# A change to a kernel

A Trainium2 kernel in Tile. Each change is traced through the code before it is run; then its result is given, and at the end why.

## The inputs

From the reference program:

~~~python
D_MODEL = 1024
BATCH = 1
SEQ = 256
DEPTH = 2
GRID_W = 64
CTX_LEN = 256
Q_BLOCK = 128
ROPE_BASE = 10000.0
EPS = 1e-6
MLA_HEADS = 8
MLA_NOPE = 64
MLA_ROPE = 32
MLA_QK = MLA_NOPE + MLA_ROPE
MLA_V = 64
MLA_Q_RANK = 384
MLA_KV_RANK = 256
GQA_HEADS = 8
GQA_KV_HEADS = 2
GQA_GROUP = GQA_HEADS // GQA_KV_HEADS
GQA_DIM = 64
FOUR_GROUPS = 4
FOUR_GROUP_DIM = 128
FOUR_WIDTH = FOUR_GROUPS * FOUR_GROUP_DIM
D_FF = 2816
CONV_W = 3
N_BRANCH = 3
KV_COLS = MLA_KV_RANK + MLA_ROPE + 2 * GQA_KV_HEADS * GQA_DIM
Q_COLS = MLA_Q_RANK + GQA_HEADS * GQA_DIM
FOUR_START = KV_COLS + Q_COLS
GATE_START = FOUR_START + FOUR_WIDTH
IN_COLS = GATE_START + N_BRANCH * D_MODEL
N_MIXERS = 3
D_HEAD = 64
ROT_DIM = D_HEAD // 4
ROPE_THETA = 500000.0
PLE_DIM = 256
RMS_EPS = 1e-6
NEG_INF = -1e30
N_NORMS = 8
A_PAIRS = ((128, 1), (512, 4), (2048, 16))
A_HEADS = 8
A_BLOCK = 64
B_HEADS = 16
B_KV_HEADS = 4
B_RADIUS = 128
B_BLOCK = 128
C_HEADS = 16
NA_ROWS = 8
NA_COLS = 16
NA_QC = 16
def setup_inputs(seed=0):
    out = dict(first_inputs(seed))
    for name, value in second_inputs(seed + 1).items():
        if name != "x":
            out[name + "_2"] = value
    return out
def setup_inputs(seed=0):
    import zlib
    import numpy as np
    out = dict(_drawn_inputs(seed))
    spreads = {}
    factors = {'g_norm1': 8.0,
     'g_norm2': 5.304,
     'g_cq': 8.0,
     'g_ckv': 8.0,
     'g_qn_mla': 8.0,
     'g_kn_mla': 8.0,
     'g_qn_gqa': 8.0,
     'g_kn_gqa': 8.0,
     'conv_b': 6.952,
     'b_sink_2': 8.0,
     'norm_g_2': 8.0}
    for name, (base, spread) in spreads.items():
        noise = np.random.default_rng([zlib.crc32(name.encode()), seed]).standard_normal(out[name].shape)
        drawn = base * np.exp(spread * noise) if base else spread * noise
        out[name] = __import__('jax').numpy.asarray(drawn.astype(out[name].dtype))
    for name, factor in factors.items():
        out[name] = (out[name] * factor).astype(out[name].dtype)
    return out
~~~

## The kernel

This version passes the check below. Parts that the changes do not touch are left out, as marked.

~~~python
from contextlib import ExitStack
import numpy as np
import concourse.bass as bass
import concourse.tile as tile
from concourse import mybir
from concourse._compat import with_exitstack
F32 = mybir.dt.float32
F32R = mybir.dt.float32r
ACTF = mybir.ActivationFunctionType
ALU = mybir.AluOpType
AXX = mybir.AxisListType.X
PSUM = bass.MemoryType.PSUM
D = 1024
KD = 8
SEQ = 256
DFF = 2816
FT = 22
EPS = 1e-6
KV_COLS = 544
GQ0 = 928
FOUR0 = 1440
GATE0 = 1952
CH = 1024
MARK = None
def mk(nc, label):
    if MARK is not None:
        MARK.append((label, nc.get_next_instruction_name()))
def f32(ap):
    return ap.bitcast(F32)
@with_exitstack
def block_kernel(ctx: ExitStack, tc: tile.TileContext, a: dict, out: bass.AP, dump=None):
    nc = tc.nc
    act, dve, pool, pe = nc.scalar, nc.vector, nc.gpsimd, nc.tensor
    const = ctx.enter_context(tc.tile_pool(name="const", bufs=1))
    wraw = ctx.enter_context(tc.tile_pool(name="wraw", bufs=4))
    wsp = ctx.enter_context(tc.tile_pool(name="wsp", bufs=4))
    b1 = ExitStack()
    st = ctx.enter_context(tc.tile_pool(name="st", bufs=6))
    macc = b1.enter_context(tc.tile_pool(name="macc", bufs=1))
    xtp = b1.enter_context(tc.tile_pool(name="xtp", bufs=1))
    pmm = ctx.enter_context(tc.tile_pool(name="pmm", bufs=6, space=PSUM))
    ptp = ctx.enter_context(tc.tile_pool(name="ptp", bufs=2, space=PSUM))
    def mmt():
        return pmm.tile([128, 512], F32, tag="mm", name="mm")
    def tpt():
        return ptp.tile([128, 512], F32, tag="tp", name="tp")
    axt, mdt = mmt, mmt
    def stat(n=1):
        return st.tile([128, n], F32, tag=f"s{n}", name=f"s{n}")
    ident = const.tile([128, 128], F32, name="ident")
    nc.sync.dma_start(out=ident, in_=a["k_ident"])
    ones = const.tile([128, 128], F32, name="ones")
    dve.memset(ones, 1.0)
    mhalf = const.tile([128, 16], F32, name="mhalf")
    dve.memset(mhalf, -0.5)
    def rows_to_cols(name, srcs):
        n = sum(s.shape[0] for s in srcs)
        r = wraw.tile([128, CH], F32, tag="raw", name="raw")
        at = 0
        for s in srcs:
            nc.sync.dma_start(out=r[at:at + s.shape[0], :128], in_=s)
            at += s.shape[0]
        return n, r
    def cols_from(name, n, r):
        p = tpt()
        pe.transpose(p[:, :n], r[:n, :128], ident[:n, :n])
        c = const.tile([128, n], F32, name=name)
        dve.tensor_copy(c, p[:, :n])
        return c
    def r128(ap):
        return ap.rearrange("a (k p) -> (a k) p", p=128)
# ... lines 72 to 74 left out
    def split(hdst, ldst, src):
        act.copy(hdst, src)
        dve.tensor_tensor(ldst, src, f32(hdst), op=ALU.subtract)
    wsps = [wsp]
    def load(w, k0, nk, c0, n):
        raw = wraw.tile([128, CH], F32, tag="raw", name="raw")
# ... lines 81 to 86 left out
        h = wp.tile([128, CH], F32R, tag="wh", name="wh")
        lo = wp.tile([128, CH], F32R, tag="wl", name="wl")
# ... lines 89 to 92 left out
    def mm3(o, lhs, rhs, start, stop):
        pe.matmul(o, lhs[0], rhs[0], start=start, stop=False)
        pe.matmul(o, lhs[0], rhs[1], start=False, stop=False)
        pe.matmul(o, lhs[1], rhs[0], start=False, stop=stop)
    def rstd_of(ssq, n, mult, eps, dst=None):
        r = stat(n) if dst is None else dst
        pool.tensor_scalar(r, ssq, mult, eps, op0=ALU.mult, op1=ALU.add)
        pool.tensor_tensor(r, r, mhalf[:, :n], op=ALU.pow)
        return r
    def tok_rstd(src, junk):
        q = stat()
        act.activation(junk, src, ACTF.Square, accum_out=q)
        return rstd_of(q, 1, 1.0 / D, EPS)
    def to_xT_plain(xn, dst, j):
        for half in range(2):
            p = tpt()
            pv = p.rearrange("p (k c) -> p k c", k=4)
            for k in range(4):
                kk = half * 4 + k
                pe.transpose(pv[:, k, :], xn[:, kk * 128:(kk + 1) * 128], ident)
            sl = (slice(None), slice(half * 4, half * 4 + 4), slice(j * 128, j * 128 + 128))
            act.copy(dst[0][sl], pv)
            dve.tensor_tensor(dst[1][sl], pv, f32(dst[0][sl]), op=ALU.subtract)
    def norm_row(wk, src, g, dst, j):
        xn = wk.tile([128, D], F32, tag="xn", name="xn")
        rs = tok_rstd(src, xn)
        dve.scalar_tensor_tensor(xn, src, rs, g, op0=ALU.mult, op1=ALU.mult)
        to_xT_plain(xn, dst, j)
    def norm_mod(wk, src, A, sh, dst, j):
        xn = wk.tile([128, D], F32, tag="xn", name="xn")
        rs = tok_rstd(src, xn)
        dve.tensor_scalar(xn, src, rs, None, op0=ALU.mult)
        for half in range(2):
            p = tpt()
            pv = p.rearrange("p (k c) -> p k c", k=4)
            xg = wk.tile([128, 4, 128], F32, tag="xg", name="xg")
# ... lines 129 to 138 left out
    xbig = [xtp.tile([128, 2 * KD * SEQ], F32R, name=f"xT{i}") for i in "hl"]
    xslot = [0]
    def new_xT(ng):
        if ng == 2:
            return tuple(b.rearrange("p (k t) -> p k t", k=KD) for b in xbig)
        xslot[0] ^= 1
        at = xslot[0] * KD * SEQ
        return tuple(b[:, at:at + KD * SEQ].rearrange("p (k t) -> p k t", k=KD) for b in xbig)
    def grp(pair, i):
        return tuple(p[:, :, i * SEQ:(i + 1) * SEQ] for p in pair)
    def tk(pair, k, j):
        return (pair[0][:, k, j * 128:j * 128 + 128], pair[1][:, k, j * 128:j * 128 + 128])
    def proj_tok(w, c0, n, xs, kts, evac, pre=()):
        nk = CH // n
        ps = [mmt() for _ in xs]
        for k0 in range(0, kts, nk):
            m = min(nk, kts - k0)
            wp = pre.pop(0) if pre else load(w, k0, m, c0, n)
            for p, (pair, j) in zip(ps, xs):
                for k in range(m):
                    mm3(p[:, :n], tk(pair, k0 + k, j), (wp[0][:, k], wp[1][:, k]),
                        k0 + k == 0, k0 + k == kts - 1)
        for i, p in enumerate(ps):
            evac(i, p)
    def bcast_rows(wk, cols, scale, dst):
        for half in range(2):
            p = tpt()
            for k in range(4):
                dg = wk.tile([128, 128], F32, tag="dg", name="dg")
                dve.tensor_scalar(dg, ident, cols[:, half * 4 + k:half * 4 + k + 1], None, op0=ALU.mult)
                pe.matmul(p[:, k * 128:(k + 1) * 128], ones, dg, start=True, stop=True)
            act.activation(dst[:, half * 512:half * 512 + 512], p, ACTF.Copy, scale=scale)
    mcols = [const.tile([128, 48, 2], F32, name=f"mcols{l}") for l in range(2)]
    def mod_rows(sp, cT32, sel, c):
        ps = mdt()
        for k2 in range(4):
            raw = sp.tile([128, 2, 512], F32, tag="mraw", name="mraw")
# ... lines 176 to 181 left out
        row = sp.tile([128, 512], F32, tag="mrow", name="mrow")
# ... lines 183 to 189 left out
    def mod_step(eng, acc, raw, k, s):
        col = cT[:, s, k:k + 1]
        if k == 0:
            eng.tensor_scalar(acc, raw, col, 0.0, op0=ALU.mult, op1=ALU.add)
        else:
            eng.scalar_tensor_tensor(acc, raw, col, acc, op0=ALU.mult, op1=ALU.add)
    def mod_finish(l, accs, f0, nf):
        ps = mdt()
        for i, (s, acc) in enumerate(accs):
            for f in range(nf):
                pe.matmul(ps[:, i * nf + f:i * nf + f + 1], acc[:, f * 128:(f + 1) * 128], ones[:, 0:1],
                          start=True, stop=True)
        for i, (s, acc) in enumerate(accs):
            dve.tensor_tensor(mcols[l][:, f0:f0 + nf, s], ps[:, i * nf:(i + 1) * nf], bmod[:, l, f0:f0 + nf], op=ALU.add)
    def mod_pieces(l, c, vecs):
        accs = []
        def piece(k2):
            raw = wraw.tile([128, CH], F32, tag="raw", name="raw").rearrange("p (k c) -> p k c", k=2)
            nc.sync.dma_start(out=raw, in_=a["w_mod"][l, k2 * 256:(k2 + 1) * 256, c * 512:(c + 1) * 512].rearrange(
                "(k p) c -> p k c", p=128))
            if k2 == 0:
                accs.extend((s, macc.tile([128, 512], F32, tag=f"acc{s}", name="acc")) for s in vecs)
            for k in range(2):
                for s, acc in accs:
                    mod_step(dve, acc, raw[:, k], 2 * k2 + k, s)
            if k2 == 3:
                mod_finish(l, accs, c * 4, 4)
# ... lines 217 to 219 left out
    def tick():
        bg_rate[1] += 1
        if bg and bg_rate[1] % bg_rate[0] == 0:
            bg.pop(0)()
    def flush():
        while bg:
            bg.pop(0)()
    def mod_scale(l, sc0, gn, s, name):
        A = const.tile([128, 8], F32, name=name)
        dve.scalar_tensor_tensor(A, mcols[l][:, sc0:sc0 + 8, s], 1.0, gn[:, l, :], op0=ALU.add, op1=ALU.mult)
        return A
    def brow(pl, name, src, n, q=pool, **kw):
        t = pl.tile([128, n], F32, name=name, **kw)
        q.dma_start(out=t, in_=src[None, :].to_broadcast([128, n]))
        return t
    def ld(pl, name, src, shape, q=pool):
        t = pl.tile(shape, F32, name=name)
        q.dma_start(out=t, in_=src)
        return t
    def small(kv, l):
# ... lines 240 to 245 left out
        def col(name, srcs):
            t = kv.tile([128, 1], F32, name=name)
            at = 0
            for v in srcs:
                n = v.shape[0]
                nc.sync.dma_start(out=t[at:at + n, :], in_=v[:, None])
                at += n
            return t
# ... lines 254 to 257 left out
        r["cq1"] = kv.tile([128, 1], F32, name="cq1")
# ... lines 259 to 263 left out
        def tab(name, rt, g, half):
            w = 2 * half
            t = kv.tile([128, 2, 2 * w], F32, name=name)
            for z, o, src in ((0, 0, 0), (1, 0, half), (1, half, 0)):
                n = w if z == 0 else half
                sl = (slice(None), slice(None), slice(z * w + o, z * w + o + n))
                pool.tensor_tensor(t[sl], rt[sl], g[:, None, src:src + n].to_broadcast([128, 2, n]), op=ALU.mult)
            return t
# ... lines 272 to 275 left out
    rows0 = at0.enter_context(tc.tile_pool(name="rows0", bufs=1))
    mk(nc, 'mods0a')
    x0 = tuple(b.rearrange("p (k t) -> p k t", k=KD) for b in xbig)
    with tc.tile_pool(name="nrm0", bufs=4) as nw, tc.tile_pool(name="start", bufs=8) as sp:
        cT32 = sp.tile([128, 8, 32], F32, name="cT32", bufs=1)
        dve.memset(cT32, 0.0)
        dve.tensor_copy(cT32[:, :, 0:2], cT.rearrange("p s k -> p k s"))
        sel = sp.tile([128, 32], F32, name="sel", bufs=1)
        dve.tensor_reduce(sel, ident.rearrange("p (q r) -> p r q", q=4), axis=AXX, op=ALU.add)
        xnT = nw.tile([128, KD, 2 * SEQ], F32, name="xnT", bufs=1)
        def tok_in(i):
            s = nw.tile([128, D], F32, tag="xin", name="xin")
            nc.sync.dma_start(out=s, in_=[a["ctx"][0], a["x"][0]][i // 2][(i % 2) * 128:(i % 2) * 128 + 128, :])
            xn = nw.tile([128, D], F32, tag="xn", name="xn", bufs=2)
# ... lines 290 to 308 left out
        A1 = [sp.tile([128, 8], F32, name=f"A1{g}", bufs=1) for g in range(2)]
        def apply(half):
            ks = slice(half * 4, half * 4 + 4)
            for g in range(2):
                dve.scalar_tensor_tensor(A1[g][:, ks], mcols[0][:, 8 + half * 4:12 + half * 4, 1 - g], 1.0, gn1[:, 0, ks],
                                         op0=ALU.add, op1=ALU.mult)
            for k in range(half * 4, half * 4 + 4):
                for g in range(2):
                    sl = (slice(None), k, slice(g * SEQ, g * SEQ + SEQ))
                    xg = sp.tile([128, SEQ], F32, tag="xg", name="xg")
                    act.activation(xg, xnT[sl], ACTF.Identity, scale=A1[g][:, k:k + 1], bias=mcols[0][:, k, 1 - g:2 - g])
                    dve.tensor_copy(x0[0][sl], xg)
                    dve.tensor_tensor(x0[1][sl], xg, f32(x0[0][sl]), op=ALU.subtract)
# ... lines 322 to 333 left out
        apply(1)
    mk(nc, 'consts')
    ctx_res = ExitStack()
    def rope(wk, v, H, half, tab, d0):
        w = 2 * half
        t1 = wk.tile([128, 512], F32, tag="rp", name="rp1")[:, :H * w].rearrange("p (h d) -> p h d", h=H)
        t2 = wk.tile([128, 512], F32, tag="rp", name="rp2")[:, :H * w].rearrange("p (h d) -> p h d", h=H)
        src = v[:, :, d0:d0 + w]
        cc, ss = tab[:, 0:w], tab[:, w:2 * w]
        dve.tensor_tensor(t1, src, cc[:, None, :].to_broadcast([128, H, w]), op=ALU.mult)
        dve.tensor_tensor(t2[:, :, :half], v[:, :, d0 + half:d0 + w],
                          ss[:, None, :half].to_broadcast([128, H, half]), op=ALU.mult)
        dve.tensor_tensor(t2[:, :, half:], v[:, :, d0:d0 + half],
                          ss[:, None, half:].to_broadcast([128, H, half]), op=ALU.mult)
        dve.tensor_tensor(src, t1, t2, op=ALU.add)
    def power(dst, src, add, n):
        pool.tensor_scalar(dst, src, 1.0, add, op0=ALU.mult, op1=ALU.add)
        pool.tensor_tensor(dst, dst, mhalf[:, :n], op=ALU.pow)
    flip = [0]
    def evac_any(dst, src, scale=None):
        flip[0] ^= 1
        if flip[0]:
            if scale is None:
                act.copy(dst, src)
            else:
                act.activation(dst, src, ACTF.Copy, scale=scale)
        elif scale is None:
            dve.tensor_copy(dst, src)
        else:
            dve.tensor_scalar(dst, src, scale, None, op0=ALU.mult)
    def transposed(dst_of, blocks, rows, scale=None):
        for i0 in range(0, len(blocks), 4):
            n = min(4, len(blocks) - i0)
            p = tpt()
            pv = p.rearrange("p (k c) -> p k c", k=4)
            for i in range(n):
                pe.transpose(pv[:rows, i, :], blocks[i0 + i], ident)
            evac_any(dst_of(i0, n), pv[:rows, :n, :], scale)
    def pipe(units):
        live = []
        for u in units:
            for g in list(live):
                if next(g, "end") == "end":
                    live.remove(g)
            next(u)
            live.append(u)
            yield
        while live:
            for g in list(live):
                if next(g, "end") == "end":
                    live.remove(g)
            yield
    def pipe_new(units):
        live = []
        for u in units:
            next(u)
            for g in list(live):
                if next(g, "end") == "end":
                    live.remove(g)
            live.append(u)
            yield
        for g in live:
            for _ in g:
                yield
    def attn_units(wk, npr, nk, q_of, k_of, v_of, r_of, dst_of):
        def unit(pr, qt, pts):
            heads = (2 * pr, 2 * pr + 1)
            n = nk * 128
            ss = []
            for h in heads:
                s = mmt()
                pe.matmul(s[:, :n], q_of(h, qt), k_of(h), start=True, stop=True)
                ss.append(s)
            yield
            ps = []
            for h, s in zip(heads, ss):
                nm = stat()
                dve.tensor_reduce(nm, s[:, :n], axis=AXX, op=ALU.max, negate=True)
                dve.tensor_tensor(nm, nm, r_of(h, qt), op=ALU.mult)
                p = wk.tile([128, 768], F32, tag="p", name="p")
                sm = stat()
                act.activation(p[:, :n], s[:, :n], ACTF.Exp, scale=r_of(h, qt), bias=nm, accum_out=sm)
                ps.append((p, sm))
            yield
            if qt == 0:
                pts.extend(wk.tile([128, 4, SEQ], F32, tag="t6", name="pt") for _ in heads)
            for e, (p, sm) in enumerate(ps):
                rc = stat()
                dve.reciprocal(rc, sm)
                dve.tensor_scalar(p[:, :n], p[:, :n], rc, None, op0=ALU.mult)
                transposed(lambda i0, m: pts[e][:, i0:i0 + m, qt * 128:qt * 128 + 128],
                           [p[:, i * 128:(i + 1) * 128] for i in range(nk)], 128)
            if qt == 1:
                yield
                av = axt()
                for kt in range(nk):
                    for e, h in enumerate(heads):
                        pe.matmul(av[e * 64:(e + 1) * 64, :SEQ], v_of(h, kt), pts[e][:, kt, :],
                                  start=kt == 0, stop=kt == nk - 1)
                evac_any(dst_of(pr), av[:, :SEQ])
        out = []
        for pr in range(npr):
            pts = []
            out += [unit(pr, qt, pts) for qt in range(2)]
        return out
    def layer(l, res, qgroups):
        ng = len(qgroups)
        w_in = a["w_in"][l]
        src_in = [a["ctx"][0], a["x"][0]]
        xA = new_xT(2)
        xT = [grp(xA, 0), grp(xA, 1)]
        xq = tuple(p[:, :, qgroups[0] * SEQ:] for p in xA)
        T = ng * SEQ
        at, sm = (at0, small0) if l == 0 else (ExitStack(), None)
        if l == 1:
            mk(nc, f'norm1 l{l}')
            sm = small(at.enter_context(tc.tile_pool(name=f"rows{l}", bufs=1)), l)
            with tc.tile_pool(name=f"nrm{l}", bufs=2) as nw:
                for g in range(2):
                    A = mod_scale(l, 8, gn1, 1 - g, f"A1{l}{g}")
# ... lines 454 to 457 left out
        with ExitStack() as es:
            oes = ExitStack()
            osk = oes.enter_context(tc.tile_pool(name=f"osk{l}", bufs=1, side="right"))
            oT = [{g: osk.tile([128, 4, SEQ], F32, name=f"oT{b}{g}") for g in qgroups} for b in range(3)]
            with at:
                wk = at.enter_context(tc.tile_pool(name=f"atw{l}", bufs=2))
                wp4 = at.enter_context(tc.tile_pool(name=f"atw4{l}", bufs=4))
                kv = at.enter_context(tc.tile_pool(name=f"kv{l}", bufs=1))
                class WK:
                    def tile(self, shape, dt, tag, name):
                        return (wp4 if tag in ("t6", "p") else wk).tile(shape, dt, tag=tag, name=name)
                wq = WK()
                toks = [(g, j) for g in range(2) for j in range(2)]
                qtoks = [(g, j) for g in qgroups for j in range(2)]
                nq = len(qtoks)
                dft_d = sm["dft_d"]
                def lhs(ts):
                    return [(xT[g], j) for g, j in ts]
                kT = kv.tile([128, 8, 512], F32, name="kT")
                vM = kv.tile([128, 4, 8, 64], F32, name="vM")
                qT = {}
                kTg = kv.tile([128, 2, 512], F32, name="kTg")
                vG = kv.tile([128, 4, 128], F32, name="vG")
                qTg = {g: kv.tile([128, 4, SEQ], F32, name=f"qTg{g}") for g in qgroups}
                rcK = kv.tile([128, 4], F32, name="rcK")
                rcQ = kv.tile([128, 4], F32, name="rcQ")
                qkr = kv.tile([128, 4], F32, name="qkr")
                krg = kv.tile([128, 4, 32], F32, name="krg")
                rqM = kv.tile([128, 4, 8], F32, name="rqM")
                rqG = kv.tile([128, 4, 8], F32, name="rqG")
                def latent(p, n, grow, rc, dst, j):
                    xn = wq.tile([128, 768], F32, tag="p", name="lat")
                    q = stat()
                    dve.tensor_tensor(xn[:, :n], p[:, :n], grow, op=ALU.mult)
                    act.activation(xn[:, 384:384 + n], p[:, :n], ACTF.Square, accum_out=q)
                    rstd_of(q, 1, 1.0 / n, EPS, dst=rc)
                    t = tpt()
                    tv = t.rearrange("p (k c) -> p k c", k=4)
                    m = n // 128
                    for k in range(m):
                        pe.transpose(tv[:, k, :], xn[:, k * 128:(k + 1) * 128], ident)
                    sl = (slice(None), slice(0, m), slice(j * 128, j * 128 + 128))
                    act.copy(dst[0][sl], tv[:, :m, :])
                    dve.tensor_tensor(dst[1][sl], tv[:, :m, :], f32(dst[0][sl]), op=ALU.subtract)
                def latent_pair(name):
                    t = wq.tile([128, 2, 3, SEQ], F32R, tag="t6", name=name)
                    return t[:, 0], t[:, 1]
                cT_ = {g: latent_pair("ckv") for g in range(2)}
                def ev_ckv(i, p):
                    g, j = toks[i]
                    kr = krg[:, i:i + 1, :]
                    junk = st.tile([128, 32], F32, tag="j32", name="junk", bufs=2)
                    act.activation(junk, p[:, 256:288], ACTF.Square, accum_out=qkr[:, i:i + 1])
                    dve.tensor_tensor(kr[:, 0], p[:, 256:288], sm["gkr"], op=ALU.mult)
                    latent(p, 256, sm["g_ckv"], rcK[:, i:i + 1], cT_[g], j)
                    if g == 1:
                        rope(wq, kr, 1, 16, sm["rk"][:, j], 0)
# ... lines 515 to 517 left out
                def ev_cq(i, p):
                    g, j = qtoks[i]
                    latent(p, 384, sm["g_cq"], rcQ[:, i:i + 1], qT_[g], j)
# ... lines 521 to 524 left out
                def ev_kvg(i, p):
# ... lines 526 to 528 left out
                    t = wq.tile([128, 768], F32, tag="p", name="kng")
# ... lines 530 to 548 left out
                for i, (g, j) in enumerate(toks):
# ... lines 550 to 555 left out
                    kn = wq.tile([128, 768], F32, tag="p", name="kn").rearrange("p (h d) -> p h d", h=8)
                    sq = wq.tile([128, 768], F32, tag="p", name="sq")[:, :512].rearrange("p (h d) -> p h d", h=8)
# ... lines 558 to 573 left out
                    transposed(lambda i0, n: kT[:96, i0:i0 + n, i * 128:i * 128 + 128],
                               [kn[:, h, :] for h in range(8)], 96, sm["ck"][:96])
                def ev_qg(i, p):
                    g, j = qtoks[i]
                    qr = wq.tile([128, 768], F32, tag="p", name="qr")[:, :512]
                    act.copy(qr.rearrange("p (i b d) -> p b i d", b=2, d=64), p.rearrange("p (b i d) -> p b i d", b=2, d=64))
                    sq = wq.tile([128, 768], F32, tag="p", name="sq")[:, :512]
                    act.activation(sq, p, ACTF.Square)
                    r = rqG[:, i, :]
                    dve.tensor_reduce(r, sq.rearrange("p (h d) -> p h d", h=8), axis=AXX, op=ALU.add)
                    power(r, r, 64 * EPS, 8)
                    if g == 1:
                        rope(wq, qr.rearrange("p (h d) -> p h d", h=8), 8, 32, sm["rgq"][:, j], 0)
                    transposed(lambda i0, n: qTg[g][:, i0:i0 + n, j * 128:j * 128 + 128],
                               [qr[:, z * 128:z * 128 + 128] for z in range(4)], 128, sm["cg0"] if g == 0 else None)
                mk(nc, 'w_in qg')
                proj_tok(w_in, GQ0, 512, lhs(qtoks), KD, ev_qg)
                def up_q(g):
                    qT[g] = kv.tile([128, 8, SEQ], F32, tag="qT", name="qT")
                    pool.memset(qT[g][96:], 0.0)
                    w_q = [load(a["w_uq"][l], 0, 3, c0, 256) for c0 in (0, 256, 512)]
                    for j in range(2):
                        i = qtoks.index((g, j))
                        ps = [mmt(), mmt()]
                        for c in range(3):
                            for k in range(3):
                                mm3(ps[c // 2][:, (c % 2) * 256:(c % 2) * 256 + 256], tk(qT_[g], k, j),
                                    (w_q[c][0][:, k], w_q[c][1][:, k]), k == 0, k == 2)
                        qn = wq.tile([128, 768], F32, tag="p", name="qn")
                        act.copy(qn[:, :512], ps[0])
                        act.copy(qn[:, 512:], ps[1][:, :256])
                        sq = wq.tile([128, 768], F32, tag="p", name="sq")
                        rc = rcQ[:, i:i + 1]
                        act.activation(sq, qn, ACTF.Square, scale=rc)
                        qv = qn.rearrange("p (h d) -> p h d", h=8)
                        r = rqM[:, i, :]
                        dve.tensor_reduce(r, sq.rearrange("p (h d) -> p h d", h=8), axis=AXX, op=ALU.add)
                        power(r, r, 96 * EPS, 8)
                        pool.tensor_scalar(r, r, rc, 0.0, op0=ALU.mult, op1=ALU.add)
                        if g == 1:
                            rope(wq, qv, 8, 16, sm["rq"][:, j], 64)
                        transposed(lambda i0, n: qT[g][:96, i0:i0 + n, j * 128:j * 128 + 128],
                                   [qv[:, h, :] for h in range(8)], 96, (sm["cq1"] if g == 1 else sm["cq0"])[:96])
                mk(nc, 'uq')
                up_q(qgroups[0])
                fx = {}
                def ev_four(i, p):
                    g, j = qtoks[i]
                    if j == 0:
                        fx[g] = wq.tile([128, 2, 512], F32, tag="t6", name="fx")
                    evac_any(fx[g][:, j, :], p)
                mk(nc, 'w_in four')
                proj_tok(w_in, FOUR0, 512, lhs(qtoks), KD, ev_four)
                mk(nc, 'dft')
                dft_l = wq.tile([128, 2, 512], F32, tag="t6", name="dft_l")
                pool.dma_start(out=dft_l, in_=a["k_dft_l"])
                def dft(g, c):
                    p = mmt()
                    for j in range(2):
                        pe.matmul(p, fx[g][:, j, c * 128:(c + 1) * 128], dft_l[:, j, :], start=j == 0, stop=j == 1)
                    mid = wq.tile([128, 512], F32, tag="rp", name="mid")
                    evac_any(mid, p)
                    yield
                    p2 = axt()
                    for z in range(2):
                        pe.matmul(p2[:, :SEQ], dft_d[:, z, :], mid[:, z * 256:(z + 1) * 256], start=z == 0, stop=z == 1)
                    evac_any(oT[2][g][:, c, :], p2[:, :SEQ])
                for _ in pipe_new([dft(g, c) for g in qgroups for c in range(4)]):
                    pass
                for g in qgroups:
                    nk = 2 if g == 0 else 4
                    mk(nc, f'attn {g}')
                    def mla(g=g, nk=nk, q=qT[g]):
                        return attn_units(
                            wq, 4, nk,
                            lambda h, qt: q[:, h, qt * 128:qt * 128 + 128],
                            lambda h: kT[:, h, :nk * 128],
                            lambda h, kt: vM[:, kt, h, :],
                            lambda h, qt: rqM[:, qtoks.index((g, qt)), h:h + 1],
                            lambda pr: oT[0][g][:, pr, :])
                    def gqa(g=g, nk=nk, q=qTg[g]):
                        return attn_units(
                            wq, 4, nk,
                            lambda h, qt: q[:, h % 4, qt * 128:qt * 128 + 128],
                            lambda h: kTg[:, h // 4, :nk * 128],
                            lambda h, kt: vG[:, kt, 64 * (h // 4):64 * (h // 4) + 64],
                            lambda h, qt: rqG[:, qtoks.index((g, qt)), h:h + 1],
                            lambda pr: oT[1][g][:, pr, :])
                    if g != qgroups[-1]:
                        for _ in pipe(mla()):
                            pass
                        up_q(qgroups[1])
                        for _ in pipe(gqa()):
                            pass
                    else:
                        for _ in pipe(mla() + gqa()):
                            pass
            if dump:
                for b in range(3):
                    for g in qgroups:
                        dump(f"oT{b}_{l}_{g}", oT[b][g], [128, 4, SEQ])
            if l == 0:
                for c in range(4, 12):
                    bg.extend(mod_pieces(0, c, (0, 1)))
            yp = es.enter_context(tc.tile_pool(name=f"yp{l}", bufs=1))
            mk(nc, 'merge')
            yT = (yp.tile([128, KD, T], F32R, name="yh"), yp.tile([128, KD, T], F32R, name="yl"))
            with ExitStack() as ms:
                ym = ms.enter_context(tc.tile_pool(name=f"ym{l}", bufs=1))
                yw = ms.enter_context(tc.tile_pool(name=f"yw{l}", bufs=2))
                yacc = ym.tile([128, KD, T], F32, name="yacc")
                for b, wb in enumerate(("w_br_mla", "w_br_gqa", "w_four")):
                    op = (yw.tile([128, 4, T], F32R, tag="oh", name="oh"),
                          yw.tile([128, 4, T], F32R, tag="ol", name="ol"))
                    for i, g in enumerate(qgroups):
                        oi = grp(op, i)
                        split(oi[0], oi[1], oT[b][g])
                    for f2 in range(4):
                        gw = [load(w_in, k0, 4, GATE0 + b * D + f2 * 256, 256) for k0 in (0, 4)]
                        gps = [mmt() for _ in range(2)]
                        for e in range(2):
                            for k in range(KD):
# ... lines 696 to 700 left out
                        for e in range(2):
                            ft = f2 * 2 + e
                            th = yw.tile([128, 512], F32, tag="th", name="th")
                            act.activation(th[:, :T], gps[e][:, :T], ACTF.Tanh, scale=0.5)
                            bp = mmt()
                            for k in range(4):
                                mm3(bp[:, :T],
# ... lines 708 to 712 left out
                            else:
                                t2 = yw.tile([128, 512], F32, tag="t2", name="t2")
# ... lines 715 to 719 left out
            oes.close()
            mk(nc, 'w_o')
            if res is None:
                res = new_res()
# ... lines 724 to 726 left out
            gw_ = es.enter_context(tc.tile_pool(name=f"gt{l}", bufs=2))
            gtb = {}
            for g in qgroups:
                gtb[g] = gw_.tile([128, D], F32, tag="gtb", name="gtb")
                bcast_rows(gw_, mcols[l][:, 16:24, 1 - g], 0.5, gtb[g])
            x2 = new_xT(ng)
            xT2 = {g: grp(x2, i) for i, g in enumerate(qgroups)}
            A2 = {g: mod_scale(l, 32, gn2, 1 - g, f"A2{l}{g}") for g in qgroups}
            ys = [(grp(yT, i), j) for i in range(ng) for j in range(2)]
            for hf in range(2):
                def ev_o(i, p):
                    g, j = qtoks[i]
                    t = gw_.tile([128, 512], F32, tag="t5", name="t5")
                    dve.tensor_tensor(t, p, gtb[g][:, hf * 512:hf * 512 + 512], op=ALU.mult)
                    r = res[g][j][:, hf * 512:hf * 512 + 512]
                    dve.tensor_tensor(r, r, t, op=ALU.add)
                    if hf == 1:
                        norm_mod(gw_, res[g][j], A2[g], mcols[l][:, 24:32, 1 - g], xT2[g], j)
                proj_tok(a["w_o"][l], hf * 512, 512, ys, KD, ev_o)
        return res, x2
    def new_res():
        px = ctx.enter_context(tc.tile_pool(name="resx", bufs=1, side="right"))
        pc = ctx_res.enter_context(tc.tile_pool(name="resc", bufs=1, side="right"))
        return [[p.tile([128, D], F32, name=f"res{g}{j}") for j in range(2)] for g, p in enumerate((pc, px))]
    def conv_ffn(l, res, xT, groups):
        ng = len(groups)
        T = ng * SEQ
# ... lines 754 to 756 left out
        with ExitStack() as es:
            gp = es.enter_context(tc.tile_pool(name=f"gT{l}", bufs=1))
            fw = es.enter_context(tc.tile_pool(name=f"fw{l}", bufs=2))
            gh = gp.tile([128, nf, ng, SEQ], F32R, name="gh")
            gl = gp.tile([128, nf, ng, SEQ], F32R, name="gl")
            gtb = {}
            for g in groups:
                gtb[g] = fw.tile([128, D], F32, tag="gtb", name="gtb")
                bcast_rows(fw, mcols[l][:, 40:48, 1 - g], 1.0, gtb[g])
            for f0, f1 in parts:
                for fp in range(f0, f1, 2):
                    u = {}
                    for half in range(2):
                        cw0 = half * DFF + fp * 128
                        wp = [load(a["w_up"][l], k0, 4, cw0, 256) for k0 in (0, 4)]
                        for e in range(2):
# ... lines 773 to 779 left out
                            uc = fw.tile([128, 512], F32, tag=f"u{half}", name="uc")[:, :T]
# ... lines 781 to 787 left out
                    for e in range(2):
# ... lines 789 to 792 left out
                        else:
                            un = fw.tile([128, SEQ], F32, tag="un", name="un")
# ... lines 795 to 826 left out
    def ffn_add(fw, p, r, gtb, hf):
        sl = slice(hf * 512, hf * 512 + 512)
        t = fw.tile([128, 512], F32, tag="t5", name="t5")
        dve.tensor_tensor(t, p, gtb[:, sl], op=ALU.mult)
        dve.tensor_tensor(r[:, sl], r[:, sl], t, op=ALU.add)
# ... lines 832 to 851 left out
    hp = ctx.enter_context(tc.tile_pool(name="hp", bufs=1, side="right"))
    h = [hp.tile([128, D], F32, name=f"h{j}") for j in range(2)]
# ... lines 854 to 860 left out
    wsps.append(ctx.enter_context(tc.tile_pool(name="wsp2", bufs=2)))
    NS = 6
# ... lines 863 to 865 left out
    LEAD = 4
    gp = ctx.enter_context(tc.tile_pool(name="grow", bufs=3))
    w2 = ctx.enter_context(tc.tile_pool(name="w2", bufs=13))
    rg = ctx.enter_context(tc.tile_pool(name="rg", bufs=1))
# ... lines 870 to 873 left out
    def w2t(name, shape=(128, 512), dt=F32):
        n = int(np.prod(shape[1:]))
        t = w2.tile([128, 512], dt, tag="w2", name=name)[:, :n]
        return t if len(shape) == 2 else t.rearrange("p (a b) -> p a b", a=shape[1])
    def use(j, key, *args):
        if j == 0:
            loaded[key] = load(*args)
            return loaded[key]
        return loaded.pop(key)
    def gain(j, i, n):
        if j == 0:
            gains[i, n] = brow(gp, "g", a["norm_g_2"][i, n], D, tag="g")
            return gains[i, n]
        return gains.pop((i, n))
    def halves():
        return [slice(0, 512), slice(512, 1024)]
    def pre_norm(j, i, n):
        g = gain(j, i, n)
        xT = tuple(rg.tile([128, KD, 128], F32R, tag=f"x{p}{j}", name="x") for p in "hl")
# ... lines 893 to 900 left out
        rs = st.tile([128, 1], F32, tag=f"rs{j}", name="rs")
# ... lines 902 to 911 left out
    def post_add(j, ys, g, fac, eps):
        q = stat(2)
        yg = [w2t("yg"), w2t("yg")]
        for hf, sl in enumerate(halves()):
            act.activation(w2t("junk"), ys[hf], ACTF.Square, accum_out=q[:, hf:hf + 1])
            dve.scalar_tensor_tensor(yg[hf], ys[hf], fac, g[:, sl], op0=ALU.mult, op1=ALU.mult)
        r = stat()
        dve.tensor_scalar(r, q[:, 0:1], q[:, 1:2], eps, op0=ALU.add, op1=ALU.add)
        pool.tensor_tensor(r, r, mhalf[:, 0:1], op=ALU.pow)
        for hf, sl in enumerate(halves()):
            dve.scalar_tensor_tensor(h[j][:, sl], yg[hf], r, h[j][:, sl], op0=ALU.mult, op1=ALU.add)
    def t1(pair, k):
        return pair[0][:, k, :], pair[1][:, k, :]
    def cols(j, key, w, kts, c0, n, lhs, p):
        nk = CH // n
        for k0 in range(0, kts, nk):
            m = min(nk, kts - k0)
            wp = use(j, (key, c0, k0), w, k0, m, c0, n)
            for k in range(m):
                mm3(p[:, :n], t1(lhs, k0 + k), (wp[0][:, k], wp[1][:, k]), k0 + k == 0, k0 + k == kts - 1)
            yield
    def rows(j, key, w, kts, lhs, ps):
        for k in range(kts):
            wp = use(j, (key, k), w, k, 1, 0, 1024)
            for hf, sl in enumerate(halves()):
                mm3(ps[hf], t1(lhs, k), (wp[0][:, 0, sl], wp[1][:, 0, sl]), k == 0, k == kts - 1)
            if k < kts - 1:
                yield
    def ffn2(j, i, n):
# ... lines 941 to 944 left out
        for c in range(6):
# ... lines 946 to 949 left out
            if c == 0:
                while j == 0 and i > 0 - n and ("attn", i if n else i - 1) not in seen:
                    yield "wait"
                t = rg.tile([128, 6144], F32R, tag=f"R{j}", name="gT")[:, :2 * FT * 128].rearrange("p (z f c) -> p z f c", z=2, f=FT)
# ... lines 954 to 967 left out
        ps = [mmt(), mmt()]
# ... lines 969 to 971 left out
    def rope16(v, H, j):
        t = [w2t(f"rp{z}")[:, :H * 16].rearrange("p (h d) -> p h d", h=H) for z in range(2)]
        cc, ss = rope2[:, j, 0:16], rope2[:, j, 16:32]
        dve.tensor_tensor(t[0], v[:, :, :16], cc[:, None, :].to_broadcast([128, H, 16]), op=ALU.mult)
        for o in range(2):
            dve.tensor_tensor(t[1][:, :, o * 8:o * 8 + 8], v[:, :, 8 - o * 8:16 - o * 8],
                              ss[:, None, o * 8:o * 8 + 8].to_broadcast([128, H, 8]), op=ALU.mult)
        dve.tensor_tensor(v[:, :, :16], t[0], t[1], op=ALU.add)
    def four_T(t, n, dst):
        p = tpt()
        pv = p.rearrange("p (k c) -> p k c", k=4)
        for k in range(n):
            pe.transpose(pv[:, k, :], t[:, k * 128:(k + 1) * 128], ident)
        evac_any(dst, pv[:, :n])
    RT = {}
    def mixer(j, i):
        A = i == 0
# ... lines 989 to 991 left out
        if j == 0:
            mask = rg.tile([128, 2, 512 if A else SEQ], F32, tag="mask", name="mask")
            pool.dma_start(out=mask, in_=a["k_mask_a" if A else "k_mask_b"])
            RT["mask"] = mask
        nrs = st.tile([128, 1], F32, tag=f"nrs{j}", name="nrs")
        pool.tensor_scalar(nrs, rs, -0.125, 0.0, op0=ALU.mult, op1=ALU.add)
        R = rg.tile([128, 6144], F32, tag=f"R{j}", name="R")
        RT[j] = R
        nkT, nqT = (12, 12) if A else (2, 8)
        def v3(t, at, n):
            return t[:, at:at + n * 128].rearrange("p (k c) -> p k c", k=n)
        def kT(t):
            return v3(t, 0, 2 * nkT).rearrange("p (k b) c -> p k b c", b=2)
        def V(t):
            return t[:, 3072:3072 + (1536 if A else 256)]
        for b in range(2):
            pool.memset(kT(R)[64 * (1 - b):64 * (1 - b) + 64, :, b], 0.0)
        qT = v3(R, 4608, nqT)
        oT = tuple(rg.tile([128, 8, 128], F32R, tag=f"o{p}{j}", name="oT") for p in "hl")
        def q_evac(p, n, c0):
            t = w2t("qk")
            if A:
                act.activation(t[:, :n * 64], p[:, :n * 64], ACTF.Copy, scale=nrs)
            else:
                act.activation(t.rearrange("p (i b d) -> p i b d", b=2, d=64),
                               p.rearrange("p (b i d) -> p i b d", b=2, d=64), ACTF.Copy, scale=nrs)
            rope16(t[:, :n * 64].rearrange("p (h d) -> p h d", h=n), n, j)
            four_T(t, n // 2, qT[:, c0:c0 + n // 2])
        def k_evac(t, n, c0):
            p = tpt()
            pv = p.rearrange("p (k c) -> p k c", k=4)
            for k in range(n):
                pe.transpose(pv[:, k, :], t[:, k * 128:(k + 1) * 128], ident)
            for b in range(2):
                r = slice(64 * b, 64 * b + 64)
                evac_any(kT(R)[r, c0:c0 + n, b], pv[r, :n])
        def qcols(half):
            if A:
                for gi in range(3):
                    p = mmt()
                    yield from cols(j, ("q", i, half, gi), w, KD, gi * 512 + half * 256, 256, xT, p)
                    q_evac(p, 4, gi * 4 + half * 2)
            else:
                p = mmt()
                yield from cols(j, ("q", i, half), w, KD, half * 512, 512, xT, p)
                q_evac(p, 8, half * 4)
# ... lines 1038 to 1061 left out
        def unit(pr):
            heads = (2 * pr, 2 * pr + 1)
            blocks = ((0, 0), (0, 1), (1, j), (2, j)) if A else ((0, 0), (0, 1))
            n = len(blocks) * 128
            ss = []
            for e, hd in enumerate(heads):
                s = mmt()
                for b, (gi, src) in enumerate(blocks):
                    if A:
                        q, k = qT[:, gi * 4 + pr, :], kT(RT[src])[:, gi * 4 + pr, e, :]
                    else:
                        q, k = qT[:, (hd // 8) * 4 + hd % 4, :], kT(RT[src])[:, hd // 8, (hd // 4) % 2, :]
                    pe.matmul(s[:, b * 128:b * 128 + 128], q, k, start=True, stop=True)
                ss.append(s)
            yield
            ps = []
            for s, hd in zip(ss, heads):
                S = w2t("S")
                nm = stat()
                if not A:
                    pool.tensor_copy(S[:, n:n + 1], nsink[:, hd:hd + 1])
                dve.tensor_tensor_reduce(S[:, :n], s[:, :n], RT["mask"][:, j, :], scale=1.0,
                                         scalar=3e38 if A else nsink[:, hd:hd + 1], op0=ALU.add, op1=ALU.min, accum_out=nm)
                sm = stat()
                w = n if A else n + 1
                act.activation(S[:, :w], S[:, :w], ACTF.Exp, scale=-1.0, bias=nm, accum_out=sm)
                ps.append((S, sm))
            yield
            pts = []
            for S, sm in ps:
                rc = stat()
                dve.reciprocal(rc, sm)
                dve.tensor_scalar(S[:, :n], S[:, :n], rc, None, op0=ALU.mult)
                PT = w2t("PT", (128, n // 128, 128))
                four_T(S, n // 128, PT)
                pts.append(PT)
            yield
            av = mmt()
            for b, (gi, src) in enumerate(blocks):
                for e, hd in enumerate(heads):
                    at = gi * 512 + hd * 64 if A else (hd // 4) * 64
                    pe.matmul(av[64 * e:64 * e + 64, :128], V(RT[src])[:, at:at + 64], pts[e][:, b, :],
                              start=b == 0, stop=b == len(blocks) - 1)
            act.copy(oT[0][:, pr, :], av[:, :128])
            dve.tensor_tensor(oT[1][:, pr, :], av[:, :128], f32(oT[0][:, pr, :]), op=ALU.subtract)
# ... lines 1107 to 1109 left out
        for _ in pipe([unit(pr) for pr in range(npr)]):
# ... lines 1111 to 1116 left out
        for _ in pipe([unit(pr) for pr in range(npr, 2 * npr)]):
# ... lines 1118 to 1122 left out
        ps = [mmt(), mmt()]
# ... lines 1124 to 1126 left out
    def tok_rows(ap, j, r):
        return ap.rearrange("(i r) c -> r i c", r=4)[2 * j + r]
    def ple(j, i):
        mk(nc, f'ple {i} t{j}')
        R = rg.tile([128, 6144], F32, tag=f"R{j}", name="Rp")
        pT = tuple(rg.tile([128, 8, 128], F32R, tag=f"o{p}{j}", name="pT") for p in "hl")
# ... lines 1133 to 1146 left out
        hrs = st.tile([128, 1], F32, tag=f"nrs{j}", name="hrs")
# ... lines 1148 to 1157 left out
    def stream(j):
        for i in range(2):
            yield from ffn2(j, i, 0)
            dump_res1(dump, f"h_{i}a", h, j)
            yield from mixer(j, i)
            dump_res1(dump, f"h_{i}b", h, j)
            yield from ffn2(j, i, 1)
            dump_res1(dump, f"h_{i}c", h, j)
            yield from ple(j, i)
            dump_res1(dump, f"h_{i}d", h, j)
        for r in range(2):
            nc.sync.dma_start(out=tok_rows(out[0], j, r), in_=h[j][64 * r:64 * r + 64, :])
# ... lines 1170 to 1181 left out
def dump_res1(dump, name, h, j):
    if dump:
        dump(f"{name}_0_{j}", h[j], [128, D])
def dump_res(dump, name, res):
    if dump:
        for g, r in enumerate(res):
            for j in range(2):
                dump(f"{name}_{g}_{j}", r[j], [128, D])
_INS = ["x", "c", "ctx", "c_ctx", "w_mod", "b_mod", "g_norm1", "g_norm2", "w_in", "g_cq", "g_ckv",
# ... lines 1191 to 1196 left out
    def tiles(m):
        return np.ascontiguousarray(m.reshape(2, 128, *m.shape[1:]).swapaxes(0, 1).astype(f))
    def axial(rot):
        n = rot // 4
        inv = (f(10000.0) ** (-np.arange(n, dtype=f) / f(n))).astype(f)
        row, col = (tok // 64).astype(f), (tok % 64).astype(f)
        ang = np.concatenate([row[:, None] * inv, col[:, None] * inv], axis=-1)
        c, s = np.cos(ang), np.sin(ang)
        return [c, c, -s, s]
# ... lines 1206 to 1229 left out
def kernel(**inputs):
# ... lines 1231 to 1234 left out
    data = {name: np.ascontiguousarray(inputs[name]) for name in _INS}
    data.update(_constants())
    for name, v in data.items():
        arrays[f"in_{name}_dram"] = v
        aps[name] = nc.dram_tensor(f"in_{name}_dram", v.shape, mybir.dt.from_np(v.dtype), kind="ExternalInput").ap()
    out = nc.dram_tensor("out_0_dram", (1, SEQ, D), F32, kind="ExternalOutput").ap()
# ... lines 1241 to 1245 left out
~~~

## The check

Each version is built for the chip and then run in the instruction-level simulator with its race detector on. The run must end, and the outputs must be finite and agree with the reference within bounds. A version can fail by a data race, a semaphore race, a deadlock, NaN or inf, wrong values, a read of memory that it has not written, or a refusal by the build. The simulator fills memory that was never written with NaN and refuses most reads of bytes that still belong to an earlier tile. Tile gives a tile its slot at its first write; tiles of one tag take their slots in the order in which the code first writes them, while other ready work may be reordered; a deadlock over slots is found when the kernel is built.

## Change 1, to the kernel above

~~~diff
--- before.py
+++ after.py
@@ -396,33 +396,51 @@
             for _ in g:
                 yield
     def attn_units(wk, npr, nk, q_of, k_of, v_of, r_of, dst_of):
+        n = nk * 128
+        one = n <= 256
         def unit(pr, qt, pts):
             heads = (2 * pr, 2 * pr + 1)
-            n = nk * 128
-            ss = []
-            for h in heads:
+            if one:
                 s = mmt()
-                pe.matmul(s[:, :n], q_of(h, qt), k_of(h), start=True, stop=True)
-                ss.append(s)
+                ss = [s[:, :n], s[:, n:2 * n]]
+            else:
+                ss = [mmt()[:, :n] for _ in heads]
+            for h, v in zip(heads, ss):
+                pe.matmul(v, q_of(h, qt), k_of(h), start=True, stop=True)
             yield
-            ps = []
-            for h, s in zip(heads, ss):
-                nm = stat()
-                dve.tensor_reduce(nm, s[:, :n], axis=AXX, op=ALU.max, negate=True)
-                dve.tensor_tensor(nm, nm, r_of(h, qt), op=ALU.mult)
+            nm, sm, rc = stat(2), stat(2), stat(2)
+            if one:
+                dve.tensor_reduce(nm, s[:, :2 * n].rearrange("p (e t) -> p e t", e=2), axis=AXX, op=ALU.max, negate=True)
                 p = wk.tile([128, 768], F32, tag="p", name="p")
-                sm = stat()
-                act.activation(p[:, :n], s[:, :n], ACTF.Exp, scale=r_of(h, qt), bias=nm, accum_out=sm)
-                ps.append((p, sm))
+                ps = [p[:, :n], p[:, n:2 * n]]
+            else:
+                ps = [wk.tile([128, 768], F32, tag="p", name="p")[:, :n] for _ in heads]
+                for e in range(2):
+                    dve.tensor_reduce(nm[:, e:e + 1], ss[e], axis=AXX, op=ALU.max, negate=True)
+            dve.tensor_tensor(nm, nm, r_of(heads[0], qt), op=ALU.mult)
+            for e in range(2):
+                act.activation(ps[e], ss[e], ACTF.Exp, scale=r_of(heads[0], qt)[:, e:e + 1], bias=nm[:, e:e + 1],
+                               accum_out=sm[:, e:e + 1])
+            yield
+            dve.reciprocal(rc, sm)
+            for e in range(2):
+                dve.tensor_scalar(ps[e], ps[e], rc[:, e:e + 1], None, op0=ALU.mult)
             yield
             if qt == 0:
-                pts.extend(wk.tile([128, 4, SEQ], F32, tag="t6", name="pt") for _ in heads)
-            for e, (p, sm) in enumerate(ps):
-                rc = stat()
-                dve.reciprocal(rc, sm)
-                dve.tensor_scalar(p[:, :n], p[:, :n], rc, None, op0=ALU.mult)
-                transposed(lambda i0, m: pts[e][:, i0:i0 + m, qt * 128:qt * 128 + 128],
-                           [p[:, i * 128:(i + 1) * 128] for i in range(nk)], 128)
+                if one:
+                    t = wk.tile([128, 2, 2, SEQ], F32, tag="t6", name="pt")
+                    pts.extend([t[:, 0], t[:, 1]])
+                    pts.append(t)
+                else:
+                    pts.extend(wk.tile([128, 4, SEQ], F32, tag="t6", name="pt") for _ in heads)
+            qs = slice(qt * 128, qt * 128 + 128)
+            if one:
+                transposed(lambda i0, m: pts[2][:, :, :, qs].rearrange("p e k t -> p (e k) t"),
+                           [p[:, i * 128:(i + 1) * 128] for i in range(4)], 128)
+            else:
+                for e in range(2):
+                    transposed(lambda i0, m: pts[e][:, i0:i0 + m, qs],
+                               [ps[e][:, i * 128:(i + 1) * 128] for i in range(nk)], 128)
             if qt == 1:
                 yield
                 av = axt()
@@ -431,11 +449,10 @@
                         pe.matmul(av[e * 64:(e + 1) * 64, :SEQ], v_of(h, kt), pts[e][:, kt, :],
                                   start=kt == 0, stop=kt == nk - 1)
                 evac_any(dst_of(pr), av[:, :SEQ])
-        out = []
         for pr in range(npr):
             pts = []
-            out += [unit(pr, qt, pts) for qt in range(2)]
-        return out
+            for qt in range(2):
+                yield unit(pr, qt, pts)
     def layer(l, res, qgroups):
         ng = len(qgroups)
         w_in = a["w_in"][l]
@@ -640,34 +657,29 @@
                     evac_any(oT[2][g][:, c, :], p2[:, :SEQ])
                 for _ in pipe_new([dft(g, c) for g in qgroups for c in range(4)]):
                     pass
-                for g in qgroups:
-                    nk = 2 if g == 0 else 4
-                    mk(nc, f'attn {g}')
-                    def mla(g=g, nk=nk, q=qT[g]):
-                        return attn_units(
+                mk(nc, 'attn')
+                def units():
+                    for g in qgroups:
+                        nk = 2 if g == 0 else 4
+                        qm, qg = qT[g], qTg[g]
+                        yield from attn_units(
                             wq, 4, nk,
-                            lambda h, qt: q[:, h, qt * 128:qt * 128 + 128],
+                            lambda h, qt: qm[:, h, qt * 128:qt * 128 + 128],
                             lambda h: kT[:, h, :nk * 128],
                             lambda h, kt: vM[:, kt, h, :],
-                            lambda h, qt: rqM[:, qtoks.index((g, qt)), h:h + 1],
+                            lambda h, qt: rqM[:, qtoks.index((g, qt)), h:h + 2],
                             lambda pr: oT[0][g][:, pr, :])
-                    def gqa(g=g, nk=nk, q=qTg[g]):
-                        return attn_units(
+                        if g != qgroups[-1]:
+                            up_q(qgroups[1])
+                        yield from attn_units(
                             wq, 4, nk,
-                            lambda h, qt: q[:, h % 4, qt * 128:qt * 128 + 128],
+                            lambda h, qt: qg[:, h % 4, qt * 128:qt * 128 + 128],
                             lambda h: kTg[:, h // 4, :nk * 128],
                             lambda h, kt: vG[:, kt, 64 * (h // 4):64 * (h // 4) + 64],
-                            lambda h, qt: rqG[:, qtoks.index((g, qt)), h:h + 1],
+                            lambda h, qt: rqG[:, qtoks.index((g, qt)), h:h + 2],
                             lambda pr: oT[1][g][:, pr, :])
-                    if g != qgroups[-1]:
-                        for _ in pipe(mla()):
-                            pass
-                        up_q(qgroups[1])
-                        for _ in pipe(gqa()):
-                            pass
-                    else:
-                        for _ in pipe(mla() + gqa()):
-                            pass
+                for _ in pipe(units()):
+                    pass
             if dump:
                 for b in range(3):
                     for g in qgroups:
~~~

### Trace

1. Hunks in order.
- Hunk 1a: `n` and `one = n <= 256` are hoisted; with `one`, both heads' scores share one "mm" tile (one PSUM bank) as `s[:, :n]` and `s[:, n:2*n]`.
- Hunk 1b: `nm, sm, rc` become `stat(2)` (tag "s2", pool `st`, bufs=6). With `one`, one "p" tile per unit and a 3-D reduce. `r_of` returns two columns.
- Hunk 1c: an added `yield` splits reciprocal and scale from the transposes. With `one`, one "t6" tile [128,2,2,256] per pair.
- Hunk 2: `attn_units` becomes a generator.
- Hunk 3: all groups run in one `pipe(units())`, with `up_q(qgroups[1])` called inside it. `r_of` slices `h:h + 2`.

2. Stages. S0: score matmuls. S1: reduce, exp (first writes of nm, p, sm). S2: reciprocal (first write of rc), scale. S3: transposes. S4, qt=1 only: `av`. `pipe` fetches unit u_t, advances the live units oldest first, then runs u_t.S0. Tick t traces u_{t-4}.S4, u_{t-3}.S3, u_{t-2}.S2, u_{t-1}.S1, u_t.S0. Layer 0 needs both groups (the `g != qgroups[-1]` branch): nk=2 gives `one`, nk=4 does not. The values of `qgroups` at the calls to `layer` are in lines left out.

3. Shared score bank. n=256, so 2n=512 fp32, exactly one bank. Both matmuls have `start=True, stop=True`. The Trainium skill, page PSUM — Partial Sum Buffer, states that a first matmul clears the written-bits of the bank and leaves the data, so head 0's scores survive and nothing accumulates afterwards. Both writes come from TensorE with the same 128-row operand shapes as before. The VectorE reduce and ScalarE exps read one tile, and Tile serializes same-bank pairs of two engines within a tensor.

4. Operands of S1 and S2. The reduce input is [128,2,256] from PSUM, output [128,2], one PSUM input. `tensor_tensor(nm, nm, r_of(...))` is [128,2] with [128,2], both from partition 0. heads[0] is 0, 2, 4, 6, so `h:h+2` ends at 8, the width of `rqM` and `rqG`. `scale` is column e, i.e. head 2pr+e, as before. sm columns 0 and 1 are both written before `reciprocal(rc, sm)`.

5. Transposed layout with `one`. Block i of p is head i//2, key tile i%2. `pts[2][:, :, :, qs]` has strides e=512, k=256, so `(e k)` merges with step 256, shape [128,4,128], equal to `pv[:128, :4, :]`. `pts[e][:, kt, :]` is t[:, e, kt, :], written half by qt=0 and half by qt=1 before S4. The size is 4 KiB per partition, within the existing t6 sizes.

6. Late binding. Does `nk` or `qm` change under live units? The lambdas close over `g, nk, qm, qg` of `units()`. `q_of` and `k_of` run in S0, in the tick of creation, so they are safe. `v_of` uses no loop variable. `r_of` (S1, one tick later) and `dst_of` (S4, four ticks later) read `g` at call time.

7. The group boundary in layer 0. Units 0–7 are MLA g=0, 8–15 GQA g=0, 16–23 MLA g=1. At tick 16, `for u in units` resumes the generator first, which sets g=1 and nk=4, before live units advance.
- u15 is (pr=3, qt=1): S1 runs at tick 16 with `rqG[:, qtoks.index((1, 1)), 6:8]`, the wrong row: written data, wrong values.
- u13 is (pr=2, qt=1): S4 at tick 17, destination `oT[1][1][:, 2, :]`.
- u15.S4 at tick 19, destination `oT[1][1][:, 3, :]`.
- u11.S4 ran at tick 15 with g=0, correct.

So `oT[1][0][:, 2:4, :]` is never written. The g=1 slices are later overwritten by units 29 and 31. The merge runs `split(oi[0], oi[1], oT[b][g])` for b=1, g=0, and `act.copy` reads the whole [128,4,256] tile, chunks 2 and 3 included. `osk0` sits on the right side, and no earlier printed right-side pool is visible (`new_res` comes later when `res is None`). This is a certain read of unwritten bytes, once the build succeeds.

8. Does the build deadlock first? Tag "s2", 6 slots. First-write order per tick: rc_{t-2}, nm_{t-1}, sm_{t-1}. nm dies in S1, sm in the next tick's S2 reciprocal, rc in its own S2. Three writes per tick, so a slot is reused two ticks later. sm_u written at tick u+1 is reused by sm_{u+2} at tick u+3, after its read at tick u+2. Each release is traced before the need.

9. Tag "p", 4 slots, nk=4. A unit's two p tiles live from S1 (tick u+1) to S3 (tick u+3). At tick t, u_{t-3}.S3 is traced first and frees two, u_{t-2} holds two, u_{t-1}.S1 takes two. Peak 4, which fits exactly. S3 needs "tp" and t6 slots; t6 is checked next.

10. Tag "t6", 4 slots, nk=4. Pair pr (units 2pr, 2pr+1) is first written at tick 2pr+3 and last read in S4 at tick 2pr+5. The next pair is first written at tick 2pr+5, after that S4 in trace order. At most four are live. The earlier t6 tiles: `qT_[1]` (lines partly left out) stays live until `up_q(1)` at tick 8. With `one`, each pair takes one tile, released before the next pair's write, so at most three slots are held. The `fx` and `dft_l` readers were all traced before the attention.

11. Tag "mm", 6 slots, nk=4. At tick t: `av` of u_{t-4}, scores of u_{t-1} live until S1, two new for u_t. At most 1+2+2=5.

12. `up_q(1)` at tick 8, traced before live units advance. Live then: u7 after S0 (one mm), u6 after S1 (one p), u5 after S2 (one p), u4 after S3. `up_q` needs `qn` and `sq` (two p), and rope uses "rp". For j=0: 2+2=4 slots. For j=1 the new `qn` takes a slot from j=0's `sq`, released by the reduce. The new `sq` takes j=0's `qn`, released by its transposes. Both releases lie inside `up_q`, so a schedule exists. mm: 1+2. `kv` has bufs=1, so the new "qT" waits for readers of `qT[0]`; the last is u7.S0 at tick 7, already traced. `qm` for g=1 is read after `qT[1]` is assigned, and `rqM` rows 2 and 3 are written there. No cycle appears, though the p margin is zero. The details of `load` are left out.

13. Layer 1 with a single group has no rebinding of `g`, so the closures stay right there.

14. Weighing. Slot counts fit in trace order, with the zero margin on "p" a possible deadlock only. The late-bound `g` is certain on every schedule in layer 0. The wrong scale in u15 is finite and goes unflagged at that point. The first detected event should be the merge's read of `oT[1][0][:, 2:4, :]`, never written. The forecast is a read of unwritten memory, with NaN from the fill as the next likely report.

Verdict before the run: it reads memory that it has not written, or goes out of bounds (chance of passing: 3 in 100).

### Result

The version read memory that it had not written, or went out of bounds.

~~~text
RuntimeError: Attempt to read data for sbuf tensor oT10_432 (id: 96) accessed memory that's potentially conflicting with
  - xg_397 (line 318, id: 87)
~~~

## Trying a fix

Step 7 found this fault. The name `oT10_432` (id 96) is `oT` with b=1, g=0, whose chunks 2 and 3 stay unwritten; some of their bytes last belonged to `xg_397` (id 87), line 318 in `apply`. Every `r_of` and `dst_of` must keep its own `g`.

~~~diff
--- before.py
+++ after.py
@@ -668,6 +668,6 @@
                             lambda h: kT[:, h, :nk * 128],
                             lambda h, kt: vM[:, kt, h, :],
-                            lambda h, qt: rqM[:, qtoks.index((g, qt)), h:h + 2],
-                            lambda pr: oT[0][g][:, pr, :])
+                            lambda h, qt, g=g: rqM[:, qtoks.index((g, qt)), h:h + 2],
+                            lambda pr, g=g: oT[0][g][:, pr, :])
                         if g != qgroups[-1]:
                             up_q(qgroups[1])
@@ -677,6 +677,6 @@
                             lambda h: kTg[:, h // 4, :nk * 128],
                             lambda h, kt: vG[:, kt, 64 * (h // 4):64 * (h // 4) + 64],
-                            lambda h, qt: rqG[:, qtoks.index((g, qt)), h:h + 2],
-                            lambda pr: oT[1][g][:, pr, :])
+                            lambda h, qt, g=g: rqG[:, qtoks.index((g, qt)), h:h + 2],
+                            lambda pr, g=g: oT[1][g][:, pr, :])
                 for _ in pipe(units()):
                     pass
~~~

The default `g=g` is taken when each lambda is made, so u13 and u15 write chunks 2 and 3 of `oT[1][0]`, and u15 scales with its own row. `q_of` and `k_of` run in the tick of creation and need nothing. No tile or slot count changes, and the build already got past the slots. The remaining risk is a wrong value or a race that the early stop hid; the counts and layouts traced leave it small. Chance of passing: 91 in 100.

The patched version passed the check.

The run confirms that the patched version passes; it was not run on a chip. The patch cures the fault, adds no wait in the code and gives up no part of the change. "Every `r_of` and `dst_of` must keep its own `g`" is too wide: the MLA calls of g=0 end at tick 11, before `g` changes at tick 16, so the two GQA bindings suffice. No run tested them apart. The code shows no other place to mend.

## Why change 1 failed

A Python lambda reads `g` from `units()` when it is called, and `pipe` resumes that generator before it advances the live units. The lambdas of the GQA units of g=0 are still being called then.

The earlier kernel was protected by `def gqa(g=g, nk=nk, q=qTg[g])`, which bound `g` per group, and it drained `pipe` before the group changed.

A chip would be harmed too (not run): the merge would take leftover bytes as four heads of attention output.

The trace in hindsight. The forecast was right. Steps 6 and 7 decided it; ticks 15, 16, 17, 19 and units 29, 31 recount correctly.

Step 12 lists "u4 after S3" as live at tick 8. Unit 4 has qt=0, ends at tick 7 and is removed; only its t6 tile stays held.

Step 14's "never written" is true of the tile slice. Step 7's "unwritten bytes" is false of part of the memory beneath it. Some of those bytes had been written earlier, under another tile.

The failing version reached the simulator, so the slot doubts of steps 8 to 12, the zero margin on "p" included, gave no deadlock. Steps 2, 7 and 13 rested on left-out `qgroups`, steps 10 and 12 on left-out `qT_` and `load`. The patched version keeps every tile and stage of the change and passed, so no further fault lay behind this one under the check.

To carry over. When per-group pipelines are merged into one generator-fed `pipe`, list every lambda that reads a variable the group loop rebinds (here `g`, `nk`, `qm` and `qg`) and find the tick at which it is called. Any call made after the generator has moved to the next group needs the variable bound at creation.
